# A change to a kernel

A Trainium2 kernel in Tile. Each change is traced through the code before it is run; then its result is given, and at the end why.

## The inputs

From the reference program:

~~~python
D_MODEL = 1024
BATCH = 1
SEQ = 256
DEPTH = 1
N_HEADS = 8
HEAD_DIM = D_MODEL // N_HEADS
ATTN_WIDTH = N_HEADS * HEAD_DIM
CONV_WIDTH = D_MODEL
CONV_KERNEL = 31
MOBA_BLOCK = 256
MOBA_TOPK = 3
Q_CHUNK = 64
D_FF = -(-8 * D_MODEL // (3 * 256)) * 256
EPS = 1e-6
IN_SPLITS = (CONV_WIDTH, CONV_WIDTH, ATTN_WIDTH, ATTN_WIDTH, ATTN_WIDTH, D_MODEL, D_MODEL)
IN_WIDTH = sum(IN_SPLITS)
kernel_name = 'hybrid_conformer_conv_moba_swiglu'
_first_inputs = setup_inputs
_narrow_inputs = setup_inputs
_drawn_inputs = setup_inputs
def setup_inputs(seed: int = 0) -> dict:
    key = jax.random.key(seed)
    ks = jax.random.split(key, 20)
    f32 = jnp.float32
    def nrm(k, shape, fan_in):
        return jax.random.normal(k, shape, f32) * (fan_in ** -0.5)
    def gain(k, shape):
        return 1.0 + 0.01 * jax.random.normal(k, shape, f32)
    def bias(k, shape):
        return 0.01 * jax.random.normal(k, shape, f32)
    return {
        'x': jax.random.normal(ks[0], (BATCH, SEQ, D_MODEL), f32),
        'norm1_g': gain(ks[1], (DEPTH, D_MODEL)),
        'w_in': nrm(ks[2], (DEPTH, D_MODEL, IN_WIDTH), D_MODEL),
        'dw_w': nrm(ks[3], (DEPTH, CONV_KERNEL, CONV_WIDTH), CONV_KERNEL),
        'dw_b': bias(ks[4], (DEPTH, CONV_WIDTH)),
        'conv_ln_g': gain(ks[5], (DEPTH, CONV_WIDTH)),
        'conv_ln_b': bias(ks[6], (DEPTH, CONV_WIDTH)),
        'w_conv_out': nrm(ks[7], (DEPTH, CONV_WIDTH, D_MODEL), CONV_WIDTH),
        'q_norm_g': gain(ks[8], (DEPTH, HEAD_DIM)),
        'k_norm_g': gain(ks[9], (DEPTH, HEAD_DIM)),
        'w_attn_out': nrm(ks[10], (DEPTH, ATTN_WIDTH, D_MODEL), ATTN_WIDTH),
        'w_out': nrm(ks[11], (DEPTH, D_MODEL, D_MODEL), D_MODEL),
        'norm2_g': gain(ks[12], (DEPTH, D_MODEL)),
        'w_ffn_gate': nrm(ks[13], (DEPTH, D_MODEL, D_FF), D_MODEL),
        'w_ffn_up': nrm(ks[14], (DEPTH, D_MODEL, D_FF), D_MODEL),
        'w_ffn_down': nrm(ks[15], (DEPTH, D_FF, D_MODEL), D_FF),
    }
def setup_inputs(seed=0):
    import zlib
    import numpy as np
    out = dict(_first_inputs(seed))
    spreads = {}
    factors = {'norm1_g': 8.0,
     'dw_b': 7.615,
     'conv_ln_g': 8.0,
     'conv_ln_b': 8.0,
     'q_norm_g': 8.0,
     'k_norm_g': 8.0,
     'norm2_g': 8.0}
    for name, (base, spread) in spreads.items():
        noise = np.random.default_rng([zlib.crc32(name.encode()), seed]).standard_normal(out[name].shape)
        drawn = base * np.exp(spread * noise) if base else spread * noise
        out[name] = __import__('jax').numpy.asarray(drawn.astype(out[name].dtype))
    for name, factor in factors.items():
        out[name] = (out[name] * factor).astype(out[name].dtype)
    return out
def setup_inputs(seed=0):
    out = dict(_narrow_inputs(seed))
    wider = {'dw_b': 4.81, 'conv_ln_g': 7.59, 'conv_ln_b': 7.52, 'norm2_g': 4.64}
    for name, times in wider.items():
        mean = out[name].mean()
        out[name] = (mean + times * (out[name] - mean)).astype(out[name].dtype)
    return out
def setup_inputs(seed=0):
    import zlib
    import numpy as np
    out = dict(_drawn_inputs(seed))
    spreads = {}
    factors = {}
    for name, (base, spread) in spreads.items():
        noise = np.random.default_rng([zlib.crc32(name.encode()), seed]).standard_normal(out[name].shape)
        drawn = base * np.exp(spread * noise) if base else spread * noise
        out[name] = __import__('jax').numpy.asarray(drawn.astype(out[name].dtype))
    for name, factor in factors.items():
        out[name] = (out[name] * factor).astype(out[name].dtype)
    return out
~~~

## The kernel

This version passes the check below. Lines that stand in the diff are not repeated here, as marked.

~~~python
# ... lines 1 to 3 stand in the diff
from concourse import mybir
from concourse.masks import make_identity
# ... lines 6 to 11 stand in the diff
P = 128
D = 1024
S = 256
T = S // P
H = 8
KC = 31
FF = 2816
KD = D // P
KF = FF // P
CW = 512
G = 2
EPS = 1e-6
BIG = 1e30
N_DW = KD * KC
C_G1, C_DB, C_LG, C_LB, C_G2 = (N_DW + KD * i for i in range(5))
C_QG = N_DW + 5 * KD
# ... lines 28 to 36 stand in the diff
    cst = ctx.enter_context(tc.tile_pool(name="cst", bufs=1))
    wp = ctx.enter_context(tc.tile_pool(name="wp", bufs=1))
    t8 = ctx.enter_context(tc.tile_pool(name="t8", bufs=2))
    sm = ctx.enter_context(tc.tile_pool(name="sm", bufs=2))
# ... lines 41 to 121 stand in the diff
                       allow_small_or_imprecise_dtypes=True)
# ... lines 123 to 152 stand in the diff
        if k == 0:
            nc.vector.tensor_scalar(cacc[:, j, :], src, w, prm[:, C_DB + j : C_DB + j + 1],
# ... lines 155 to 348 stand in the diff
    from concourse.bass_utils import run_bass_kernel_spmd
    def cols(w):
        k, n = w.shape
        return w.reshape(k // (G * P), G, P, n // CW, CW).transpose(3, 0, 2, 1, 4)
    def vec(v):
        return v.reshape(-1, P).T
    i = {name: np.asarray(a) for name, a in inputs.items()}
    x = i["x"].reshape(S, D)
    gate, up = i["w_ffn_gate"][0], i["w_ffn_up"][0]
    gu = np.stack([gate.reshape(D, FF // 256, 256), up.reshape(D, FF // 256, 256)], axis=2).reshape(D, 2 * FF)
# ... lines 359 to 369 stand in the diff
        "w_gu": cols(gu),
        "w_dn": cols(i["w_ffn_down"][0]),
    }
    nc = bacc.Bacc("TRN2", target_bir_lowering=False, num_devices=1)
    feed, args = {}, []
    for name, a in arrays.items():
        a = np.ascontiguousarray(a)
        feed[f"in_{name}"] = a
        args.append(nc.dram_tensor(f"in_{name}", a.shape, mybir.dt.from_np(a.dtype), kind="ExternalInput").ap())
    o = nc.dram_tensor("out_0", (S, D), F32, kind="ExternalOutput").ap()
    with tile.TileContext(nc) as tc:
        hybrid_block(tc, *args, o)
    r = run_bass_kernel_spmd(nc, [feed], core_ids=[0])
    return r.results[0]["out_0"].reshape(1, S, D)
~~~

## The check

Each version is built for the chip and then run in the instruction-level simulator with its race detector on. The run must end, and the outputs must be finite and agree with the reference within bounds. A version can fail by a data race, a semaphore race, a deadlock, NaN or inf, wrong values, a read of memory that it has not written, or a refusal by the build. The simulator fills memory that was never written with NaN and refuses most reads of bytes that still belong to an earlier tile. Tile gives a tile its slot at its first write; tiles of one tag take their slots in the order in which the code first writes them, while other ready work may be reordered; a deadlock over slots is found when the kernel is built.

## Change 1, to the kernel above

~~~diff
--- before.py
+++ after.py
@@ -1,3 +1,4 @@
+from collections import defaultdict
 from contextlib import ExitStack
 import concourse.bass as bass
 import concourse.tile as tile
@@ -6,6 +7,7 @@
 from concourse._compat import with_exitstack
 F32 = mybir.dt.float32
 F32R = mybir.dt.float32r
+BF16 = mybir.dt.bfloat16
 AF = mybir.ActivationFunctionType
 ALU = mybir.AluOpType
 PSUM = bass.MemoryType.PSUM
@@ -28,9 +30,15 @@
 C_KG = C_QG + 1
 N_PAR = C_KG + 1
 RAW_BUFS = 6
-SPL_BUFS = 7
-DMA_AHEAD = 12
-SPLIT_AHEAD = 6
+SPL_BUFS = 8
+AHEAD = 6
+TAPS = 5
+HEAD_STEP = 3
+WARM = 8
+class Chunk:
+    def __init__(self, name, w, lhs, nk, done):
+        self.name, self.w, self.lhs, self.nk, self.done = name, w, lhs, nk, done
+        self.acc = None
 @with_exitstack
 def hybrid_block(ctx: ExitStack, tc: tile.TileContext, x, xT, par, w_in, w_co, w_ao, w_o, w_gu, w_dn, out):
     nc = tc.nc
@@ -41,81 +49,63 @@
     ps = ctx.enter_context(tc.tile_pool(name="ps", bufs=1, space=PSUM))
     early = ctx.enter_context(ExitStack())
     ea = early.enter_context(tc.tile_pool(name="ea", bufs=1))
-    pieces = []
-    for w, order, nk in (
-        (w_in, (2, 0, 3, 1, 4, 6, 8, 5, 7, 9, 10, 11, 12, 13), KD),
-        (w_ao, (0, 1), KD),
-        (w_co, (0, 1), KD),
-        (w_o, (0, 1), KD),
-        (w_gu, range(FF // 256), KD),
-        (w_dn, (0, 1), KF),
-    ):
-        for c in order:
-            pieces += [w[c, g] for g in range(nk // G)]
+    ctx.enter_context(tc.manual_schedule())
+    def bank(name, *shape):
+        return ps.tile([P, *shape], F32, tag="tr", bufs=4, name=name)
+    slots = []
+    jobs, late = defaultdict(list), defaultdict(list)
+    def add(*chunks):
+        n = chunks[0].nk // G
+        parts = [range(n)] if len(chunks) == 1 else [range(n // 2), range(n // 2, n)]
+        for part in parts:
+            for c in chunks:
+                slots.extend((c, g) for g in part)
     raw, hi, lo = {}, {}, {}
-    at = {"dma": 0, "split": 0, "use": 0}
+    at = {"dma": 0, "split": 0}
     def stream_dma(upto):
-        while at["dma"] < min(upto, len(pieces)):
+        while at["dma"] < min(upto, len(slots)):
             i = at["dma"]
+            c, g = slots[i]
             raw[i] = wp.tile([P, G, CW], F32, tag="raw", bufs=RAW_BUFS, name=f"raw{i}")
-            nc.sync.dma_start(raw[i], pieces[i])
+            nc.sync.dma_start(raw[i], c.w[g])
             at["dma"] += 1
     def stream_split(upto):
-        while at["split"] < min(upto, len(pieces)):
+        while at["split"] < min(upto, len(slots)):
             i = at["split"]
-            stream_dma(i + 1)
             hi[i] = wp.tile([P, G, CW], F32R, tag="whi", bufs=SPL_BUFS, name=f"whi{i}")
             lo[i] = wp.tile([P, G, CW], F32R, tag="wlo", bufs=SPL_BUFS, name=f"wlo{i}")
             r = raw.pop(i)
             nc.scalar.copy(hi[i], r)
             nc.vector.tensor_sub(lo[i], r, hi[i].bitcast(F32))
             at["split"] += 1
-    side = []
-    def drain(n):
-        for _ in range(min(n, len(side))):
-            side.pop(0)()
-    def chunk(lhs, nk, per_piece=0, t_outer=False):
-        xh, xl = lhs
-        acc = [ps.tile([P, CW], F32, tag="mm", bufs=4, name=f"mm{at['use']}_{t}") for t in range(T)]
-        n = nk // G
-        first = at["use"]
-        mine = []
-        for g in range(n):
-            i = first + g
-            stream_dma(i + DMA_AHEAD)
-            stream_split(i + SPLIT_AHEAD)
-            if not t_outer:
-                for j in range(G):
-                    k = g * G + j
-                    for t in range(T):
-                        mm(acc[t], xh, xl, i, j, k, t, nk)
-                hi.pop(i), lo.pop(i)
-            drain(per_piece)
-        at["use"] += n
-        return acc
-    def mm(a, xh, xl, i, j, k, t, nk):
-        tok = slice(t * P, (t + 1) * P)
-        nc.tensor.matmul(a, xh[:, k, tok], hi[i][:, j, :], start=(k == 0), stop=False)
-        nc.tensor.matmul(a, xh[:, k, tok], lo[i][:, j, :], start=False, stop=False)
-        nc.tensor.matmul(a, xl[:, k, tok], hi[i][:, j, :], start=False, stop=(k == nk - 1))
     def pair(name):
         return (
             t8.tile([P, KD, S], F32R, tag="t8h", name=name + "h"),
             t8.tile([P, KD, S], F32R, tag="t8l", name=name + "l"),
         )
+    def mm3(c, i, g, t):
+        xh, xl = c.lhs()
+        tok = slice(t * P, (t + 1) * P)
+        for j in range(G):
+            k = g * G + j
+            nc.tensor.matmul(c.acc[t], xh[:, k, tok], hi[i][:, j, :], start=(k == 0), stop=False)
+            nc.tensor.matmul(c.acc[t], xh[:, k, tok], lo[i][:, j, :], start=False, stop=False)
+            nc.tensor.matmul(c.acc[t], xl[:, k, tok], hi[i][:, j, :], start=False, stop=(k == c.nk - 1))
     prm = cst.tile([P, N_PAR], F32, name="prm")
     nc.scalar.dma_start(prm, par)
     xt = ea.tile([P, KD, S], F32, tag="vs", name="xt")
-    nc.sync.dma_start(xt[:, 0:2, :], xT[:, 0:2, :])
-    stream_dma(1)
-    nc.sync.dma_start(xt[:, 2:8, :], xT[:, 2:8, :])
-    stream_dma(5)
     xs = cst.tile([P, T, D], F32, name="xs")
-    nc.scalar.dma_start(xs, x.rearrange("(t p) d -> p t d", p=P))
+    warm = cst.tile([P, CW], BF16, name="warm")
+    nc.vector.memset(warm, 0.0)
+    wps = bank("wps", CW)
+    for _ in range(WARM):
+        nc.tensor.matmul(wps, warm[:, :P], warm, start=True, stop=True)
     ident = cst.tile([P, P], F32, name="ident")
     make_identity(nc, ident)
     mhalf = cst.tile([P, 8], F32, name="mhalf")
     nc.gpsimd.memset(mhalf, -0.5)
+    aT = ea.tile([P, KD, KC - 1 + S], F32, tag="aT", name="aT")
+    nc.gpsimd.memset(aT[:, :, : KC - 1], 0.0)
     dist = cst.tile([P, 3, P], F32, name="dist")
     for b, base in ((0, 0), (1, -P), (2, 0)):
         nc.gpsimd.iota(dist[:, b, :], pattern=[[1, P]], base=base, channel_multiplier=-1,
@@ -123,30 +113,22 @@
     for b in (0, 2):
         nc.gpsimd.affine_select(out=dist[:, b, :], in_=dist[:, b, :], compare_op=ALU.is_ge, fill=-BIG,
                                 base=0, pattern=[[-1, P]], channel_multiplier=1)
-    aT = ea.tile([P, KD, KC - 1 + S], F32, tag="aT", name="aT")
-    nc.gpsimd.memset(aT[:, :, : KC - 1], 0.0)
-    gqs = cst.tile([P, 1], F32, name="gqs")
-    nc.vector.tensor_scalar_mul(gqs, prm[:, C_QG : C_QG + 1], float(P) ** -0.5)
     def rsqrt_mean(o, ss, n, width):
         nc.vector.tensor_scalar(o, ss, 1.0 / n, EPS, op0=ALU.mult, op1=ALU.add)
         nc.gpsimd.tensor_tensor(o, o, mhalf[:, :width], op=ALU.pow)
-    xg = pair("xg")
-    for k in range(KD):
-        g = prm[:, C_G1 + k : C_G1 + k + 1]
-        nc.scalar.activation(xg[0][:, k, :], xt[:, k, :], AF.Copy, scale=g)
-        nc.vector.scalar_tensor_tensor(xg[1][:, k, :], xt[:, k, :], g, xg[0][:, k, :].bitcast(F32),
-                                       op0=ALU.mult, op1=ALU.subtract)
-        if k == 1:
-            stream_split(2)
-    junk = wp.tile([P, D], F32, tag="junk", name="junk")
-    ss = sm.tile([P, T], F32, name="ss")
-    for t in range(T):
-        nc.scalar.activation(junk, xs[:, t, :], AF.Square, accum_out=ss[:, t : t + 1])
+    xg, aoT, yT, mT, hT = {}, {}, {}, {}, {}
     rstd = cst.tile([P, T], F32, name="rstd")
-    rsqrt_mean(rstd, ss, D, T)
+    rhalf = cst.tile([P, T], F32, name="rhalf")
+    rstd2 = cst.tile([P, T], F32, name="rstd2")
+    gqs = cst.tile([P, 1], F32, name="gqs")
     def r1(t):
         return rstd[:, t : t + 1]
     cacc = ea.tile([P, KD, S], F32, tag="cacc", name="cacc")
+    yt = {}
+    bst = sm.tile([P, T, 4, 6], F32, bufs=1, name="bst")
+    mv = sm.tile([P, T, 2], F32, bufs=1, name="mv")
+    lr = sm.tile([P, T], F32, bufs=1, name="lr")
+    taps = []
     def conv_tap(j, k):
         w = prm[:, j * KC + k : j * KC + k + 1]
         src = aT[:, j, k : k + S]
@@ -155,194 +137,346 @@
                                     op0=ALU.mult, op1=ALU.add)
         else:
             nc.vector.scalar_tensor_tensor(cacc[:, j, :], src, w, cacc[:, j, :], op0=ALU.mult, op1=ALU.add)
-    def conv_block(b, gate, up):
+    def run_taps(slot, n):
+        for _ in range(min(n, len(taps))):
+            p, k, j = taps.pop(0)
+            conv_tap(2 * p + j, k)
+            if k == KC - 1 and j == 1:
+                jobs[slot + 1].append(lambda: norm_stats(p))
+                if p == KD // 2 - 1:
+                    late[slot + 1].append(norm_scale)
+                    jobs[slot + 2].append(lambda: norm_back(0))
+                    jobs[slot + 3].append(lambda: norm_back(1))
+    def conv_done(p):
+        def done(slot, acc):
+            a = {}
+            def gate():
+                for t in range(T):
+                    sg = sm.tile([P, 256], F32, tag="e0", name=f"csg{p}{t}")
+                    nc.scalar.activation(sg, acc[t][:, :256], AF.Sigmoid, scale=r1(t))
+                    a[t] = sm.tile([P, 256], F32, tag="e1", name=f"ca{p}{t}")
+                    nc.vector.scalar_tensor_tensor(a[t], acc[t][:, 256:], r1(t), sg, op0=ALU.mult, op1=ALU.mult)
+            def turn():
+                tr = bank(f"atr{p}", 2, S)
+                for j in range(2):
+                    for t in range(T):
+                        nc.tensor.transpose(tr[:, j, t * P : (t + 1) * P], a[t][:, j * P : (j + 1) * P], ident)
+                nc.scalar.copy(aT[:, 2 * p : 2 * p + 2, KC - 1 :], tr)
+                taps.extend((p, k, j) for k in range(KC) for j in range(2))
+            jobs[slot + 1].append(gate)
+            jobs[slot + 2].append(turn)
+        return done
+    def norm_stats(p):
+        if not yt:
+            yt[0] = ea.tile([P, T, D], F32, tag="vs", name="yt")
+        tr = bank(f"ytr{p}", T, 256)
         for t in range(T):
-            sg = sm.tile([P, CW], F32, tag="e0", name=f"csg{b}{t}")
-            nc.scalar.activation(sg, gate[t], AF.Sigmoid, scale=r1(t))
-            a = sm.tile([P, CW], F32, tag="e1", name=f"ca{b}{t}")
-            nc.vector.scalar_tensor_tensor(a, up[t], r1(t), sg, op0=ALU.mult, op1=ALU.mult)
-            tr = ps.tile([P, 4, P], F32, tag="tr", bufs=2, name=f"atr{b}{t}")
-            for j in range(4):
-                nc.tensor.transpose(tr[:, j, :], a[:, j * P : (j + 1) * P], ident)
-            o = KC - 1 + t * P
-            nc.scalar.copy(aT[:, 4 * b : 4 * b + 4, o : o + P], tr)
-        for j0 in (0, 2):
-            for k in range(KC):
-                for j in (j0, j0 + 1):
-                    side.append(lambda j=4 * b + j, k=k: conv_tap(j, k))
+            for j in range(2):
+                nc.tensor.transpose(tr[:, t, j * P : (j + 1) * P], cacc[:, 2 * p + j, t * P : (t + 1) * P], ident)
+        nc.scalar.copy(yt[0][:, :, p * 256 : (p + 1) * 256], tr)
+        for t in range(T):
+            nc.vector.bn_stats(bst[:, t, p, :], tr[:, t, :])
+    def norm_scale():
+        for t in range(T):
+            nc.vector.bn_aggr(mv[:, t, :], bst[:, t])
+        nc.vector.tensor_scalar_add(lr, mv[:, :, 1], EPS)
+        nc.gpsimd.tensor_tensor(lr, lr, mhalf[:, :T], op=ALU.pow)
+        for t in range(T):
+            nc.vector.tensor_scalar(yt[0][:, t, :], yt[0][:, t, :], mv[:, t, 0:1], lr[:, t : t + 1],
+                                    op0=ALU.subtract, op1=ALU.mult)
+    def norm_back(half):
+        if not yT:
+            yT[0] = pair("y")
+        yh, yl = yT[0]
+        for k2 in (4 * half, 4 * half + 2):
+            tr = bank(f"yb{k2}", 2, S)
+            sl = sm.tile([P, 2, S], F32, tag="u", name=f"sl{k2}")
+            for j in range(2):
+                k = k2 + j
+                for t in range(T):
+                    nc.tensor.transpose(tr[:, j, t * P : (t + 1) * P], yt[0][:, t, k * P : (k + 1) * P], ident)
+                nc.scalar.activation(sl[:, j, :], tr[:, j, :], AF.Silu, bias=prm[:, C_LB + k : C_LB + k + 1],
+                                     scale=prm[:, C_LG + k : C_LG + k + 1])
+            nc.scalar.copy(yh[:, k2 : k2 + 2, :], sl)
+            nc.vector.tensor_sub(yl[:, k2 : k2 + 2, :], sl, yh[:, k2 : k2 + 2, :].bitcast(F32))
+    vs = {}
+    qk = {}
+    def normed(name, b):
+        def done(slot, acc):
+            st = {}
+            def squares():
+                sq = st["sq"] = sm.tile([P, T, 4], F32, tag="sq", name="sq")
+                for t in range(T):
+                    for h in range(4):
+                        junk = sm.tile([P, P], F32, tag="junk", name="junk")
+                        nc.scalar.activation(junk, acc[t][:, h * P : (h + 1) * P], AF.Square, scale=r1(t),
+                                             accum_out=sq[:, t, h : h + 1])
+            def root():
+                m = st["m"] = sm.tile([P, T, 4], F32, tag="m", name="m")
+                rsqrt_mean(m.rearrange("p t h -> p (t h)"), st["sq"].rearrange("p t h -> p (t h)"), P, 8)
+                for t in range(T):
+                    nc.vector.tensor_scalar_mul(m[:, t, :], m[:, t, :], r1(t))
+            def scale():
+                o = qk[name, b] = ea.tile([P, T, CW], F32, tag=name, name=f"{name}{b}")
+                for h in range(4):
+                    for t in range(T):
+                        nc.scalar.activation(o[:, t, h * P : (h + 1) * P], acc[t][:, h * P : (h + 1) * P], AF.Copy,
+                                             scale=st["m"][:, t, h : h + 1])
+            jobs[slot + 1].append(squares)
+            late[slot + 1].append(root)
+            jobs[slot + 2].append(scale)
+        return done
+    def v_done(b):
+        def done(slot, acc):
+            def evac():
+                if not vs:
+                    vs[0] = ea.tile([P, T, D], F32, tag="vs", name="vs")
+                for t in range(T):
+                    nc.scalar.activation(vs[0][:, t, b * CW : (b + 1) * CW], acc[t], AF.Copy, scale=r1(t))
+            jobs[slot + 1].append(evac)
+            for i in range(4):
+                head(slot + 1 + HEAD_STEP * i, 4 * b + i)
+        return done
+    def head(slot, h):
+        hs = slice((h % 4) * P, (h % 4 + 1) * P)
+        vh = slice(h * P, (h + 1) * P)
+        halves = ((0, slice(0, 1)), (1, slice(1, 3)))
+        s = {}
+        def turn():
+            tq = bank(f"tq{h}", 4, P)
+            for i, n in enumerate("qk"):
+                for t in range(T):
+                    nc.tensor.transpose(tq[:, 2 * i + t, :], qk[n, h // 4][:, t, hs], ident)
+            s["q"] = sm.tile([P, S], F32, tag="qT", name=f"qT{h}")
+            s["k"] = sm.tile([P, S], F32, tag="kT", name=f"kT{h}")
+            nc.scalar.activation(s["q"], tq[:, 0:2, :], AF.Copy, scale=gqs)
+            nc.scalar.activation(s["k"], tq[:, 2:4, :], AF.Copy, scale=prm[:, C_KG : C_KG + 1])
+            s["bias"] = sm.tile([P, 3, P], F32, tag="bias", name=f"bias{h}")
+            nc.scalar.mul(s["bias"], dist, 2.0 ** (-8.0 * (h + 1) / H))
+        def score():
+            s["sc"] = bank(f"sc{h}", 4, P)
+            nc.tensor.matmul(s["sc"][:, 0, :], s["q"][:, :P], s["k"][:, :P], start=True, stop=True)
+            nc.tensor.matmul(s["sc"][:, 1:3, :], s["q"][:, P:], s["k"], start=True, stop=True)
+        def soft():
+            sx = s["bias"]
+            p = s["p"] = sm.tile([P, 3, P], F32, tag="p", name=f"p{h}")
+            nmx = sm.tile([P, T], F32, tag="nmx", name=f"nmx{h}")
+            den = sm.tile([P, T], F32, tag="den", name=f"den{h}")
+            for t, b in halves:
+                nc.vector.tensor_tensor_reduce(sx[:, b, :], s["sc"][:, b, :], s["bias"][:, b, :], scale=-1.0,
+                                               scalar=3.0e38, op0=ALU.add, op1=ALU.min, accum_out=nmx[:, t : t + 1])
+            for t, b in halves:
+                nc.scalar.activation(p[:, b, :], sx[:, b, :], AF.Exp, bias=nmx[:, t : t + 1], scale=-1.0,
+                                     accum_out=den[:, t : t + 1])
+            s["den"] = den
+        def divide():
+            nc.vector.reciprocal(s["den"], s["den"])
+            for t, b in halves:
+                nc.scalar.activation(s["p"][:, b, :], s["p"][:, b, :], AF.Copy, scale=s["den"][:, t : t + 1])
+        def turn_p():
+            tp = bank(f"tp{h}", 4, P)
+            for i in range(3):
+                nc.tensor.transpose(tp[:, i, :], s["p"][:, i, :], ident)
+            s["pT"] = sm.tile([P, 3, P], F32, tag="pT", name=f"pT{h}")
+            nc.scalar.copy(s["pT"], tp[:, 0:3, :])
+        def values():
+            if not aoT:
+                aoT[0] = pair("ao")
+            pv = bank(f"pv{h}", S)
+            nc.tensor.matmul(pv, vs[0][:, 0, vh], s["pT"][:, 0:2, :], start=True, stop=False)
+            nc.tensor.matmul(pv[:, P:], vs[0][:, 1, vh], s["pT"][:, 2, :], start=False, stop=True)
+            nc.scalar.copy(aoT[0][0][:, h, :], pv)
+            s["pv"] = pv
+        def rest():
+            nc.vector.tensor_sub(aoT[0][1][:, h, :], s["pv"], aoT[0][0][:, h, :].bitcast(F32))
+        jobs[slot].append(turn)
+        jobs[slot + 1].append(score)
+        late[slot + 1].append(soft)
+        late[slot + 2].append(divide)
+        jobs[slot + 3].append(turn_p)
+        jobs[slot + 4].append(values)
+        late[slot + 4].append(rest)
+    sgs = ea.tile([P, 2, T, D], F32, tag="sgs", name="sgs")
+    mg = sgs[:, 1]
+    def gate_done(i, b):
+        def done(slot, acc):
+            def evac():
+                for t in range(T):
+                    nc.scalar.activation(sgs[:, i, t, b * CW : (b + 1) * CW], acc[t], AF.Tanh,
+                                         scale=rhalf[:, t : t + 1])
+            jobs[slot + 1].append(evac)
+        return done
+    def attn_done(b):
+        cols = slice(b * CW, (b + 1) * CW)
+        def done(slot, acc):
+            def evac():
+                for t in range(T):
+                    nc.vector.scalar_tensor_tensor(mg[:, t, cols], mg[:, t, cols], 1.0, acc[t],
+                                                   op0=ALU.add, op1=ALU.mult)
+            late[slot + 1].append(evac)
+        return done
+    def merge_done(b):
+        cols = slice(b * CW, (b + 1) * CW)
+        def done(slot, acc):
+            def evac():
+                for t in range(T):
+                    u = sm.tile([P, CW], F32, tag="u", name=f"u{b}{t}")
+                    nc.vector.scalar_tensor_tensor(u, sgs[:, 0, t, cols], 1.0, acc[t], op0=ALU.add, op1=ALU.mult)
+                    nc.vector.tensor_add(mg[:, t, cols], mg[:, t, cols], u)
+            def turn():
+                if not mT:
+                    mT[0] = pair("m")
+                mh, ml = mT[0]
+                for k2 in (4 * b, 4 * b + 2):
+                    tr = bank(f"mtr{k2}", 2, S)
+                    for j in range(2):
+                        for t in range(T):
+                            nc.tensor.transpose(tr[:, j, t * P : (t + 1) * P],
+                                                mg[:, t, (k2 + j) * P : (k2 + j + 1) * P], ident)
+                    nc.scalar.activation(mh[:, k2 : k2 + 2, :], tr, AF.Copy, scale=0.5)
+                    nc.vector.scalar_tensor_tensor(ml[:, k2 : k2 + 2, :], tr, 0.5, mh[:, k2 : k2 + 2, :].bitcast(F32),
+                                                   op0=ALU.mult, op1=ALU.subtract)
+            jobs[slot + 1].append(evac)
+            jobs[slot + 3].append(turn)
+        return done
+    s2 = sm.tile([P, T, 2], F32, bufs=1, name="s2")
+    def out_done(b):
+        cols = slice(b * CW, (b + 1) * CW)
+        def done(slot, acc):
+            def evac():
+                for t in range(T):
+                    nc.vector.tensor_add(xs[:, t, cols], xs[:, t, cols], acc[t])
+            def turn():
+                if not hT:
+                    hT[0] = pair("h")
+                hh, hl = hT[0]
+                for k2 in (4 * b, 4 * b + 2):
+                    tr = bank(f"htr{k2}", 2, S)
+                    for j in range(2):
+                        k = k2 + j
+                        g = prm[:, C_G2 + k : C_G2 + k + 1]
+                        for t in range(T):
+                            nc.tensor.transpose(tr[:, j, t * P : (t + 1) * P], xs[:, t, k * P : (k + 1) * P], ident)
+                        nc.scalar.activation(hh[:, k, :], tr[:, j, :], AF.Copy, scale=g)
+                        nc.vector.scalar_tensor_tensor(hl[:, k, :], tr[:, j, :], g, hh[:, k, :].bitcast(F32),
+                                                       op0=ALU.mult, op1=ALU.subtract)
+            def squares():
+                for t in range(T):
+                    junk = sm.tile([P, CW], F32, tag="u", name="junk2")
+                    nc.scalar.activation(junk, xs[:, t, cols], AF.Square, accum_out=s2[:, t, b : b + 1])
+                if b:
+                    nc.vector.tensor_add(rstd2, s2[:, :, 0], s2[:, :, 1])
+                    rsqrt_mean(rstd2, rstd2, D, T)
+            jobs[slot + 1].append(evac)
+            jobs[slot + 2].append(turn)
+            late[slot + 2].append(squares)
+        return done
+    ff = {}
+    def ffn_done(c):
+        def done(slot, acc):
+            f = {}
+            def gate():
+                for t in range(T):
+                    r = rstd2[:, t : t + 1]
+                    sg = sm.tile([P, 256], F32, tag="e0", name=f"fs{c}{t}")
+                    nc.scalar.activation(sg, acc[t][:, :256], AF.Silu, scale=r)
+                    f[t] = sm.tile([P, 256], F32, tag="e1", name=f"f{c}{t}")
+                    nc.vector.scalar_tensor_tensor(f[t], acc[t][:, 256:], r, sg, op0=ALU.mult, op1=ALU.mult)
+            def turn():
+                if not ff:
+                    early.close()
+                    late_pool = ctx.enter_context(tc.tile_pool(name="ff", bufs=1))
+                    ff[0] = (late_pool.tile([P, KF, S], F32R, name="fh"), late_pool.tile([P, KF, S], F32R, name="fl"))
+                fh, fl = ff[0]
+                k2 = slice(2 * c, 2 * c + 2)
+                tr = bank(f"ftr{c}", 2, S)
+                for j in range(2):
+                    for t in range(T):
+                        nc.tensor.transpose(tr[:, j, t * P : (t + 1) * P], f[t][:, j * P : (j + 1) * P], ident)
+                nc.scalar.copy(fh[:, k2, :], tr)
+                nc.vector.tensor_sub(fl[:, k2, :], tr, fh[:, k2, :].bitcast(F32))
+            jobs[slot + 1].append(gate)
+            jobs[slot + 2].append(turn)
+        return done
+    def store(b, t, acc, parts):
+        w = CW // parts
+        for i in range(parts):
+            cols = slice(b * CW + i * w, b * CW + (i + 1) * w)
+            o = sm.tile([P, w], F32, tag="u", name=f"o{b}{t}{i}")
+            nc.vector.tensor_add(o, acc[t][:, i * w : (i + 1) * w], xs[:, t, cols])
+            nc.sync.dma_start(out[t * P : (t + 1) * P, cols], o)
+    def down_done(b):
+        def done(slot, acc):
+            if b == 0:
+                late[slot + 1].append(lambda: [store(b, t, acc, 1) for t in range(T)])
+        return done
+    for p in range(KD // 2):
+        add(Chunk(f"conv{p}", w_in[p], lambda: xg[0], KD, conv_done(p)))
     for b in range(2):
-        gate = chunk(xg, KD, 4 if b else 0)
-        up = chunk(xg, KD, 4 if b else 0)
-        conv_block(b, gate, up)
-    vs = ea.tile([P, T, D], F32, tag="vs", name="vs")
-    aoT = pair("ao")
-    def normed(pt, name):
-        o = ea.tile([P, T, CW], F32, tag=name, name=name)
-        sq = sm.tile([P, T, 4], F32, tag="sq", name="sq")
-        for t in range(T):
-            for h in range(4):
-                nc.scalar.activation(junk[:, :P], pt[t][:, h * P : (h + 1) * P], AF.Square, scale=r1(t),
-                                     accum_out=sq[:, t, h : h + 1])
-        m = sm.tile([P, T, 4], F32, tag="m", name="m")
-        rsqrt_mean(m.rearrange("p t h -> p (t h)"), sq.rearrange("p t h -> p (t h)"), P, 8)
-        for t in range(T):
-            nc.vector.tensor_scalar_mul(m[:, t, :], m[:, t, :], r1(t))
-            nc.vector.tensor_tensor(o[:, t, :].rearrange("p (h d) -> p h d", h=4),
-                                    pt[t].rearrange("p (h d) -> p h d", h=4),
-                                    m[:, t, :, None].to_broadcast([P, 4, P]), op=ALU.mult)
-        return o
-    def head(h, qn, kn):
-        hs = slice((h % 4) * P, (h % 4 + 1) * P)
-        bias = sm.tile([P, 3, P], F32, tag="bias", name=f"bias{h}")
-        nc.scalar.mul(bias, dist, 2.0 ** (-8.0 * (h + 1) / H))
-        tq = ps.tile([P, 4, P], F32, tag="tr", bufs=2, name=f"tq{h}")
-        for i, src in enumerate((qn, kn)):
-            for t in range(T):
-                nc.tensor.transpose(tq[:, 2 * i + t, :], src[:, t, hs], ident)
-        qT = sm.tile([P, S], F32, tag="qT", name=f"qT{h}")
-        kT = sm.tile([P, S], F32, tag="kT", name=f"kT{h}")
-        nc.scalar.activation(qT, tq[:, 0:2, :], AF.Copy, scale=gqs)
-        nc.scalar.activation(kT, tq[:, 2:4, :], AF.Copy, scale=prm[:, C_KG : C_KG + 1])
-        sc = ps.tile([P, 4, P], F32, tag="at", bufs=2, name=f"sc{h}")
-        nc.tensor.matmul(sc[:, 0, :], qT[:, :P], kT[:, :P], start=True, stop=True)
-        nc.tensor.matmul(sc[:, 1:3, :], qT[:, P:], kT, start=True, stop=True)
-        s = sm.tile([P, 3, P], F32, tag="s", name=f"s{h}")
-        p = sm.tile([P, 3, P], F32, tag="p", name=f"p{h}")
-        nmx = sm.tile([P, T], F32, tag="nmx", name=f"nmx{h}")
-        den = sm.tile([P, T], F32, tag="den", name=f"den{h}")
-        for t, b in ((0, slice(0, 1)), (1, slice(1, 3))):
-            nc.vector.tensor_tensor_reduce(s[:, b, :], sc[:, b, :], bias[:, b, :], scale=-1.0, scalar=3.0e38,
-                                           op0=ALU.add, op1=ALU.min, accum_out=nmx[:, t : t + 1])
-            nc.scalar.activation(p[:, b, :], s[:, b, :], AF.Exp, bias=nmx[:, t : t + 1], scale=-1.0,
-                                 accum_out=den[:, t : t + 1])
-        nc.vector.reciprocal(den, den)
-        for t, b in ((0, slice(0, 1)), (1, slice(1, 3))):
-            nc.vector.tensor_scalar_mul(p[:, b, :], p[:, b, :], den[:, t : t + 1])
-        tp = ps.tile([P, 4, P], F32, tag="tr", bufs=2, name=f"tp{h}")
-        for i in range(3):
-            nc.tensor.transpose(tp[:, i, :], p[:, i, :], ident)
-        pT = sm.tile([P, 3, P], F32, tag="pT", name=f"pT{h}")
-        nc.scalar.copy(pT, tp[:, 0:3, :])
-        pv = ps.tile([P, S], F32, tag="at", bufs=2, name=f"pv{h}")
-        vh = slice(h * P, (h + 1) * P)
-        nc.tensor.matmul(pv, vs[:, 0, vh], pT[:, 0:2, :], start=True, stop=False)
-        nc.tensor.matmul(pv[:, P:], vs[:, 1, vh], pT[:, 2, :], start=False, stop=True)
-        nc.scalar.copy(aoT[0][:, h, :], pv)
-        nc.vector.tensor_sub(aoT[1][:, h, :], pv, aoT[0][:, h, :].bitcast(F32))
-    for b in range(2):
-        qn = normed(chunk(xg, KD, 5), "qn")
-        kn = normed(chunk(xg, KD, 5), "kn")
-        v = chunk(xg, KD, 5)
-        for t in range(T):
-            nc.scalar.activation(vs[:, t, b * CW : (b + 1) * CW], v[t], AF.Copy, scale=r1(t))
-        for h in range(4 * b, 4 * b + 4):
-            head(h, qn, kn)
-    sgs = ea.tile([P, 2, T, D], F32, tag="sgs", name="sgs")
+        add(Chunk(f"q{b}", w_in[4 + b], lambda: xg[0], KD, normed("q", b)))
+        add(Chunk(f"k{b}", w_in[6 + b], lambda: xg[0], KD, normed("k", b)))
+        add(Chunk(f"v{b}", w_in[8 + b], lambda: xg[0], KD, v_done(b)))
     for i in range(2):
         for b in range(2):
-            a = chunk(xg, KD, 5)
+            add(Chunk(f"g{i}{b}", w_in[10 + 2 * i + b], lambda: xg[0], KD, gate_done(i, b)))
+    for b in range(2):
+        add(Chunk(f"ao{b}", w_ao[b], lambda: aoT[0], KD, attn_done(b)))
+    add(*(Chunk(f"co{b}", w_co[b], lambda: yT[0], KD, merge_done(b)) for b in range(2)))
+    add(*(Chunk(f"wo{b}", w_o[b], lambda: mT[0], KD, out_done(b)) for b in range(2)))
+    ffn = [Chunk(f"gu{c}", w_gu[c], lambda: hT[0], KD, ffn_done(c)) for c in range(FF // 256)]
+    add(*ffn[:2])
+    for c in ffn[2:]:
+        add(c)
+    for b in range(2):
+        add(Chunk(f"dn{b}", w_dn[b], lambda: ff[0], KF, down_done(b)))
+    xg[0] = pair("xg")
+    for q in range(4):
+        nc.sync.dma_start(xt[:, 2 * q : 2 * q + 2, :], xT[:, 2 * q : 2 * q + 2, :])
+        stream_dma(q + 1)
+    nc.sync.dma_start(xs, x.rearrange("(t p) d -> p t d", p=P))
+    stream_dma(AHEAD)
+    for q in range(4):
+        for k in (2 * q, 2 * q + 1):
+            g = prm[:, C_G1 + k : C_G1 + k + 1]
+            nc.scalar.activation(xg[0][0][:, k, :], xt[:, k, :], AF.Copy, scale=g)
+            nc.vector.scalar_tensor_tensor(xg[0][1][:, k, :], xt[:, k, :], g, xg[0][0][:, k, :].bitcast(F32),
+                                           op0=ALU.mult, op1=ALU.subtract)
+        stream_split(q + 1)
+    def first_norm():
+        ss = sm.tile([P, T, 2], F32, bufs=1, name="ss")
+        for t in range(T):
+            for b in range(2):
+                junk = sm.tile([P, CW], F32, tag="u", name="junk1")
+                nc.scalar.activation(junk, xs[:, t, b * CW : (b + 1) * CW], AF.Square, accum_out=ss[:, t, b : b + 1])
+        nc.vector.tensor_add(rstd, ss[:, :, 0], ss[:, :, 1])
+        rsqrt_mean(rstd, rstd, D, T)
+        nc.vector.tensor_scalar_mul(rhalf, rstd, 0.5)
+        nc.vector.tensor_scalar_mul(gqs, prm[:, C_QG : C_QG + 1], float(P) ** -0.5)
+    late[1].append(first_norm)
+    n = len(slots)
+    tail = 3
+    for slot, (c, g) in enumerate(slots):
+        for job in jobs.pop(slot, ()):
+            job()
+        if g == 0:
+            c.acc = [ps.tile([P, CW], F32, tag="mm", bufs=4, name=f"{c.name}_{t}") for t in range(T)]
+        if slot < n - tail:
             for t in range(T):
-                nc.scalar.activation(sgs[:, i, t, b * CW : (b + 1) * CW], a[t], AF.Sigmoid, scale=r1(t))
-    mg = sgs[:, 1]
-    for b in range(2):
-        a = chunk(aoT, KD, 5)
-        cols = slice(b * CW, (b + 1) * CW)
-        for t in range(T):
-            nc.vector.tensor_mul(mg[:, t, cols], a[t], mg[:, t, cols])
-    drain(len(side))
-    yt = ea.tile([P, T, D], F32, tag="vs", name="yt")
-    mv = sm.tile([P, T, 2], F32, name="mv")
-    lr = sm.tile([P, T], F32, name="lr")
-    for t in range(T):
-        st = sm.tile([P, 2, 6], F32, tag="st", name=f"st{t}")
-        for b in range(2):
-            tr = ps.tile([P, 4, P], F32, tag="tr", bufs=2, name=f"ytr{b}{t}")
-            for j in range(4):
-                nc.tensor.transpose(tr[:, j, :], cacc[:, 4 * b + j, t * P : (t + 1) * P], ident)
-            cols = slice(b * CW, (b + 1) * CW)
-            nc.scalar.copy(yt[:, t, cols], tr.rearrange("p j c -> p (j c)"))
-            nc.vector.bn_stats(st[:, b, :], tr.rearrange("p j c -> p (j c)"))
-        nc.vector.bn_aggr(mv[:, t, :], st)
-        rsqrt_mean(lr[:, t : t + 1], mv[:, t, 1:2], 1, 1)
-        nc.vector.tensor_scalar(yt[:, t, :], yt[:, t, :], mv[:, t, 0:1], lr[:, t : t + 1],
-                                op0=ALU.subtract, op1=ALU.mult)
-    yT = pair("y")
-    for k2 in range(0, KD, 2):
-        tr = ps.tile([P, 2, S], F32, tag="tr", bufs=2, name=f"yb{k2}")
-        sl = sm.tile([P, 2, S], F32, tag="e0", name=f"sl{k2}")
-        for j in range(2):
-            k = k2 + j
+                mm3(c, slot, g, t)
+        elif slot == n - 1:
             for t in range(T):
-                nc.tensor.transpose(tr[:, j, t * P : (t + 1) * P], yt[:, t, k * P : (k + 1) * P], ident)
-            nc.scalar.activation(sl[:, j, :], tr[:, j, :], AF.Silu, bias=prm[:, C_LB + k : C_LB + k + 1],
-                                 scale=prm[:, C_LG + k : C_LG + k + 1])
-        nc.vector.tensor_copy(yT[0][:, k2 : k2 + 2, :], sl)
-        nc.vector.tensor_sub(yT[1][:, k2 : k2 + 2, :], sl, yT[0][:, k2 : k2 + 2, :].bitcast(F32))
-    mT = None
-    for b in range(2):
-        a = chunk(yT, KD)
-        if mT is None:
-            mT = pair("m")
-        cols = slice(b * CW, (b + 1) * CW)
-        for t in range(T):
-            u = sm.tile([P, CW], F32, tag="e1", name=f"u{b}{t}")
-            nc.vector.tensor_mul(u, a[t], sgs[:, 0, t, cols])
-            nc.vector.tensor_add(mg[:, t, cols], mg[:, t, cols], u)
-        for k2 in range(4 * b, 4 * b + 4, 2):
-            tr = ps.tile([P, 2, S], F32, tag="tr", bufs=2, name=f"mtr{k2}")
-            for j in range(2):
-                for t in range(T):
-                    nc.tensor.transpose(tr[:, j, t * P : (t + 1) * P], mg[:, t, (k2 + j) * P : (k2 + j + 1) * P],
-                                        ident)
-            nc.scalar.copy(mT[0][:, k2 : k2 + 2, :], tr)
-            nc.vector.tensor_sub(mT[1][:, k2 : k2 + 2, :], tr, mT[0][:, k2 : k2 + 2, :].bitcast(F32))
-    hT = None
-    s2 = sm.tile([P, T, 2], F32, name="s2")
-    for b in range(2):
-        a = chunk(mT, KD)
-        if hT is None:
-            hT = pair("h")
-        cols = slice(b * CW, (b + 1) * CW)
-        for t in range(T):
-            nc.vector.tensor_add(xs[:, t, cols], xs[:, t, cols], a[t])
-        for k in range(4 * b, 4 * b + 4):
-            g = prm[:, C_G2 + k : C_G2 + k + 1]
-            tr = ps.tile([P, 2, P], F32, tag="tr", bufs=2, name=f"htr{k}")
-            for t in range(T):
-                nc.tensor.transpose(tr[:, t, :], xs[:, t, k * P : (k + 1) * P], ident)
-            trf = tr.rearrange("p t c -> p (t c)")
-            nc.scalar.activation(hT[0][:, k, :], trf, AF.Copy, scale=g)
-            nc.vector.scalar_tensor_tensor(hT[1][:, k, :], trf, g, hT[0][:, k, :].bitcast(F32),
-                                           op0=ALU.mult, op1=ALU.subtract)
-        for t in range(T):
-            nc.scalar.activation(junk[:, :CW], xs[:, t, cols], AF.Square, accum_out=s2[:, t, b : b + 1])
-    rstd2 = cst.tile([P, T], F32, name="rstd2")
-    nc.vector.tensor_add(rstd2, s2[:, :, 0], s2[:, :, 1])
-    rsqrt_mean(rstd2, rstd2, D, T)
-    early.close()
-    late = ctx.enter_context(tc.tile_pool(name="late", bufs=1))
-    fh = late.tile([P, KF, S], F32R, name="fh")
-    fl = late.tile([P, KF, S], F32R, name="fl")
-    for c in range(FF // 256):
-        a = chunk(hT, KD)
-        tr = ps.tile([P, 2, S], F32, tag="tr", bufs=2, name=f"ftr{c}")
-        for t in range(T):
-            r = rstd2[:, t : t + 1]
-            sg = sm.tile([P, 256], F32, tag="e0", name=f"fs{c}{t}")
-            nc.scalar.activation(sg, a[t][:, :256], AF.Silu, scale=r)
-            f = sm.tile([P, 256], F32, tag="e1", name=f"f{c}{t}")
-            nc.vector.scalar_tensor_tensor(f, a[t][:, 256:], r, sg, op0=ALU.mult, op1=ALU.mult)
-            for j in range(2):
-                nc.tensor.transpose(tr[:, j, t * P : (t + 1) * P], f[:, j * P : (j + 1) * P], ident)
-        nc.scalar.copy(fh[:, 2 * c : 2 * c + 2, :], tr)
-        nc.vector.tensor_sub(fl[:, 2 * c : 2 * c + 2, :], tr, fh[:, 2 * c : 2 * c + 2, :].bitcast(F32))
-    for b in range(2):
-        a = chunk((fh, fl), KF)
-        cols = slice(b * CW, (b + 1) * CW)
-        for t in range(T):
-            o = sm.tile([P, CW], F32, tag="e1", name=f"o{b}{t}")
-            nc.vector.tensor_add(o, a[t], xs[:, t, cols])
-            nc.sync.dma_start(out[t * P : (t + 1) * P, cols], o)
+                for i in range(tail):
+                    mm3(c, n - tail + i, g - tail + 1 + i, t)
+                store(1, t, c.acc, 2)
+        stream_dma(slot + AHEAD + RAW_BUFS)
+        stream_split(slot + AHEAD)
+        run_taps(slot, TAPS - 3)
+        for job in late.pop(slot, ()):
+            job()
+        run_taps(slot, 3)
+        if g == c.nk // G - 1:
+            c.done(slot, c.acc)
+    assert not taps and not jobs and not late
 def kernel(**inputs):
     import numpy as np
     import concourse.bacc as bacc
@@ -359,11 +493,15 @@
     dw = i["dw_w"][0].reshape(KC, KD, P).transpose(2, 1, 0).reshape(P, N_DW)
     par = np.concatenate([dw] + [vec(i[n][0]) for n in (
         "norm1_g", "dw_b", "conv_ln_g", "conv_ln_b", "norm2_g", "q_norm_g", "k_norm_g")], axis=1)
+    w_in = i["w_in"][0]
+    cu, cg = (w_in[:, j * D : (j + 1) * D].reshape(D, KD // 2, 256) for j in range(2))
+    conv = np.stack([cg, cu], axis=2).reshape(D, 2 * D)
+    w_in = np.concatenate([conv, w_in[:, 2 * D :]], axis=1)
     arrays = {
         "x": x,
         "xT": x.T.reshape(KD, P, S).transpose(1, 0, 2),
         "par": par,
-        "w_in": cols(i["w_in"][0]),
+        "w_in": cols(w_in),
         "w_co": cols(i["w_conv_out"][0]),
         "w_ao": cols(i["w_attn_out"][0]),
         "w_o": cols(i["w_out"][0]),
~~~

### Trace

1. Hunks in order.
- Imports: `defaultdict`, `BF16`.
- Constants: `SPL_BUFS` 7 to 8, `AHEAD` 6, `TAPS` 5, `HEAD_STEP` 3, `WARM` 8, class `Chunk`.
- Body head: `tc.manual_schedule()`, `bank` (PSUM tag "tr", 4 bufs), lists `slots`, `jobs`, `late`, and reworked streaming.
- Setup: `warm` matmuls, `aT` zeroing moved up, `rhalf` and `bst`/`mv`/`lr` added.
- Conv: pair-wise gate, turn, taps; `norm_stats`, `norm_scale`, `norm_back` using `yt` (pool `ea`, tag "vs").
- Attention: tiles tagged "q" and "k" in `ea`, `vs` under tag "vs", and a staged `head`.
- Gates become Tanh; merge, output, FFN and store become callbacks.
- Main loop over slots; host reorders the conv columns of `w_in`.

2. Slot numbers. With `nk // G` = 4, conv0..3 take 0-15, q0 16-19, k0 20-23, v0 24-27, q1 28-31, k1 32-35, v1 36-39, gates 40-55, ao 56-63, co 64-71, wo 72-79, gu0/gu1 80-87, gu2..gu10 88-123, dn 124-145. So n = 146.

3. Does PSUM fit? "tr" has 4 banks and "mm" 4, each tile at most 2 KiB: 8 banks, exactly the eight that exist. `wps` takes one "tr" slot and has no later reader. Its bf16 operands and fp32 output are legal for TensorE.

4. SBUF bytes per partition. `cst`: 1184 + 8192 + 1024 + 512 + 32 + 1536 + 128 = 12608. `wp`: 6·4096 + 16·4096 = 90112. `t8`: 4·8192 = 32768. `sm`: 22528 for the large tags, 256 for the small double-buffered ones, 320 for the single ones = 23104. `ea`: vs 8192, aT 9152, cacc 8192, q 4096, k 4096, sgs 16384 = 50112. The sum is 208704, below about 208 KiB. The later `ff` pool needs 45056 after `early.close()`, less than 50112. Space holds.

5. Weight stream. Before the loop, raw 0..5 are loaded and splits 0..3 made. Slot 0 issues `stream_dma(12)`, then `stream_split(6)`: raw6 reuses raw0, whose split readers are already emitted, but raw10 and raw11 wait for raws 4 and 5, split immediately after. Those splits read DMAs 4 and 5, queued on sync ahead of the waiting ones, so no cycle. hi/lo reach at most index slot+5 against 8 buffers, so their old readers are earlier matmuls. At the end `mm3` uses slots 143..145 together, within 8 buffers.

6. "mm" banks. q0's accumulators are read by `scale` at `jobs[21]`; v0 takes those banks at slot 24. co0 finishes at 69 and is evacuated at 70, before wo0 at 72. gu1 finishes at 87 and is gated at 88, before gu3 at 92. The rotation is in order.

7. Tap schedule. conv0 finishes at slot 3; `turn` runs in `jobs[5]` and adds 62 taps. Five go per slot, two then three; the queue never empties before index 247, at slot 54. The last tap of pair 0 is index 61: slot 5+12 = 17, second of the first run. It adds `jobs[slot + 1].append(lambda: norm_stats(p))`, so `norm_stats(0)` runs at slot 18.

8. Who owns tag "vs" then? `yt[0] = ea.tile([P, T, D], F32, tag="vs", name="yt")` is created at slot 18 and first written there by `nc.scalar.copy(yt[0][:, :, p * 256 : (p + 1) * 256], tr)`. It takes the single slot after `xt`, whose readers were all emitted before the loop. That handover is fine.

9. Next user: v0 finishes at 27, so `evac` runs in `jobs[28]` and makes `vs[0] = ea.tile([P, T, D], F32, tag="vs", name="vs")`. Pool `ea` has `bufs=1`. Its first write is a ScalarE activation needing the slot of `yt`. Is `yt` finished? No: `norm_stats` callbacks write it at slots 30, 43 and 55, `norm_scale` rewrites it at late[55], `norm_back` reads it at 56 and 57. A slot is released only after all of a tile's accessors.

10. Can those accesses go first? The copy into `yt` at slot 30 is also on ScalarE, behind the slot 28 activation. The Trainium skill's PSUM page states that the ScalarE queue is strict FIFO. Under `tc.manual_schedule()` the emitted order is taken to be kept, which the name indicates though its body is not printed. The activation waits for `yt`, and `yt` waits for copies behind that activation. This is a closed cycle.

11. The same pattern at tags "q" and "k". q1 finishes at 31, and `scale` in `jobs[33]` writes `qk["q", 1]` into the one "q" slot. Heads 0..3 turn at 28, 31, 34, 37, reading `qk[n, h // 4]`, so q0 is still needed at 34 and 37. ScalarE stalls at 33, ahead of head 1's `divide`; head 1's `turn_p` at 34 needs its result, so head 3's transposes, behind it on TensorE, cannot be reached. A second cycle, independent of `yt`.

12. The lambda's binding. `p` belongs to the frame of `run_taps` and is read when the lambda runs. Index 61 ends its run, so p stays 0. Index 123 lies in slot 29's second run (122, 123, 124), and tap 124 sets p = 2. At slot 30 `norm_stats(2)` runs: it reads `cacc[:, 5, :]`, first written by tap 125 later in slot 30. Index 185 is followed by 186 in its run, giving `norm_stats(3)` early. Thus `bst` and `yt` for pair 1 are never written. This would be an unwritten read, but needs execution to be met.

13. Remaining arithmetic. Tanh with `rhalf`, plus 1, times 0.5 at `mT` reproduces the sigmoid product. Host stacking `[cg, cu]` matches gate in `:256` and value in `256:`. h's first half is ready at 79 and its second at 81, before slots 80 and 84. No fault here.

14. Ranking. The single "vs" slot contains a same-queue cycle in the emitted order and "q"/"k" another; slot deadlocks are found at build, before the simulator could meet the unwritten `cacc[:, 5, :]`. The forecast is a deadlock. The residual doubt is how manual scheduling handles the slots; if it let them through, the unwritten read would be next.

Verdict before the run: it deadlocks (chance of passing: 3 in 100).

### Result

The version deadlocked.

~~~text
DeadlockException: Deadlock detected!
Tile vs_958 (needed by I-959, InstActivation from kernel.py::235) is waiting for a slot of tag 'vs' (without tag= or offset=, a tile's tag is its name) of pool 'ea' (bufs=1); all of that tag's slots are held by yt_653.
Tile raw39_986 (needed by I-987, InstDMACopy from kernel.py::70) is waiting for a slot of tag 'raw' of pool 'wp' (bufs=6); all of that tag's slots are held by raw33_799, raw34_822, raw35_864, raw36_901, raw37_924, raw38_947.
If the tiles on a line above must be live at the same time, raise bufs= for their tag or give some of them another tag.
  line 518, in kernel: with tile.TileContext(nc) as tc:
~~~

## Trying a fix

Steps 9 and 10 found this fault: `vs_958` waits for tag 'vs', bufs=1, held by `yt_653`; `raw39_986` only queues behind that stall. A repair must give `yt` other storage: `cacc` costs no bytes. Steps 11 and 12 are mended too.

~~~diff
--- before.py
+++ after.py
@@ -125,5 +125,5 @@
         return rstd[:, t : t + 1]
     cacc = ea.tile([P, KD, S], F32, tag="cacc", name="cacc")
-    yt = {}
+    yt = cacc.rearrange("p (q t) c -> p t q c", t=T)
     bst = sm.tile([P, T, 4, 6], F32, bufs=1, name="bst")
     mv = sm.tile([P, T, 2], F32, bufs=1, name="mv")
@@ -143,5 +143,5 @@
             conv_tap(2 * p + j, k)
             if k == KC - 1 and j == 1:
-                jobs[slot + 1].append(lambda: norm_stats(p))
+                jobs[slot + 1].append(lambda p=p: norm_stats(p))
                 if p == KD // 2 - 1:
                     late[slot + 1].append(norm_scale)
@@ -168,11 +168,9 @@
         return done
     def norm_stats(p):
-        if not yt:
-            yt[0] = ea.tile([P, T, D], F32, tag="vs", name="yt")
         tr = bank(f"ytr{p}", T, 256)
         for t in range(T):
             for j in range(2):
                 nc.tensor.transpose(tr[:, t, j * P : (j + 1) * P], cacc[:, 2 * p + j, t * P : (t + 1) * P], ident)
-        nc.scalar.copy(yt[0][:, :, p * 256 : (p + 1) * 256], tr)
+        nc.scalar.copy(cacc[:, 2 * p : 2 * p + 2, :], tr)
         for t in range(T):
             nc.vector.bn_stats(bst[:, t, p, :], tr[:, t, :])
@@ -183,5 +181,5 @@
         nc.gpsimd.tensor_tensor(lr, lr, mhalf[:, :T], op=ALU.pow)
         for t in range(T):
-            nc.vector.tensor_scalar(yt[0][:, t, :], yt[0][:, t, :], mv[:, t, 0:1], lr[:, t : t + 1],
+            nc.vector.tensor_scalar(yt[:, t], yt[:, t], mv[:, t, 0:1], lr[:, t : t + 1],
                                     op0=ALU.subtract, op1=ALU.mult)
     def norm_back(half):
@@ -195,5 +193,5 @@
                 k = k2 + j
                 for t in range(T):
-                    nc.tensor.transpose(tr[:, j, t * P : (t + 1) * P], yt[0][:, t, k * P : (k + 1) * P], ident)
+                    nc.tensor.transpose(tr[:, j, t * P : (t + 1) * P], cacc[:, k2 + t, j * P : (j + 1) * P], ident)
                 nc.scalar.activation(sl[:, j, :], tr[:, j, :], AF.Silu, bias=prm[:, C_LB + k : C_LB + k + 1],
                                      scale=prm[:, C_LG + k : C_LG + k + 1])
@@ -218,5 +216,5 @@
                     nc.vector.tensor_scalar_mul(m[:, t, :], m[:, t, :], r1(t))
             def scale():
-                o = qk[name, b] = ea.tile([P, T, CW], F32, tag=name, name=f"{name}{b}")
+                o = qk[name, b] = ea.tile([P, T, CW], F32, tag="sgs" if (name, b) == ("q", 0) else name, name=f"{name}{b}")
                 for h in range(4):
                     for t in range(T):
~~~

Each normalised pair overwrites its own finished part of `cacc`, so 'vs' passes only from `xt` to `vs`. q0 borrows the 'sgs' slot from 21 to 37, before `sgs` is first written at 44; k1 is written at 37 after head 3's turn. The total stays 208704 bytes. Binding `p` early makes each pair's statistics its own. The risks are the rearranged view and any fault that the build had not reached; passing is likely. Chance of passing: 83 in 100.

The patched version passed the check.

The run confirms that the combined patch builds and agrees with the reference; it was not run on a chip. No run tested the `cacc`, "sgs" and `p=p` hunks singly. The patch cures the fault and keeps the slot schedule. It gives up a separate `yt`, and ties the first write of `sgs` to q0's last read. A tag of its own for `yt`, or for `vs`, would also serve, once bytes were freed, so the try's words that a repair must give `yt` other storage are too strong.

## Why change 1 failed

The rule is that a tag gives a slot on only after every access of the tile that holds it, so an engine queue must not reach the next tile's first write ahead of an access that this write waits for, or ahead of work that such an access needs. The message shows the wait and its holder. Before the change, straight-line code protected these lines: all heads had read `vs`, and `drain(len(side))` had run, before `yt` was made.

On a chip. The build stops while the instructions are being ordered, so no program exists and nothing reaches a chip.

The trace in hindsight. The forecast was right, and steps 8 to 10 decided it with the slot numbers the code gives. One detail proves false: steps 11 and 14 put a cycle at tag "k" as well as at "q". k1 finishes at slot 35, so its `scale` joins `jobs[37]` after head 3's `turn`, which was put there at slot 27; the last read of k0 is therefore emitted before the first write of k1. The patched version leaves tag "k" single and passes. Step 10 rested on a guess that manual scheduling keeps the emitted order; the result supports it.

The second cycle, step 11, recounts correctly for tag "q", but no run showed it alone. The patched version removes it with the "sgs" slot. The late-bound `p` of step 12 also recounts; it too was mended before any run could meet it.

To carry over. When a change turns straight-line code into slot-numbered callbacks under a manual schedule, list for each tag the slot of every tile's first write and last access, and compare each tile with the one whose buffer it takes; with one buffer, as here, that is the tile before it. If the first write is emitted before that tile's last access, the two must not close a cycle: neither the access nor anything it needs may stand behind the waiting write. The load of `raw10` in step 5 is emitted before the split of `raw4` and is harmless, because that split and the load it reads do not stand behind it.
